# A change to a kernel

A Trainium2 kernel in raw Bass. Each change is traced through the code before it is run; then its result is given, and at the end why.

## The inputs

From the reference program:

~~~python
D_MODEL = 1024
BATCH = 1
SEQ = 256
DEPTH = 2
N_A_LAYERS = DEPTH // 2
N_B_LAYERS = DEPTH - N_A_LAYERS
CONV_WIDTH = 3
D_FF = 2816
N_HEADS = 8
QK_NOPE_DIM = 128
QK_ROPE_DIM = 64
V_HEAD_DIM = 128
Q_LORA_RANK = 512
KV_LORA_RANK = 256
ROPE_THETA = 10000.0
RMS_EPS = 1e-6
Q_BLOCK = 128
DEPTH_2 = 1
GRID_W = 64
CTX_LEN = 256
N_MIXERS = 3
EPS = 1e-6
D_FF_2 = 4 * D_MODEL
N_DIRS = 2
GLA_HEADS = 4
GLA_DK = D_MODEL // 2
GLA_DV = D_MODEL
GLA_HK = GLA_DK // GLA_HEADS
GLA_HV = GLA_DV // GLA_HEADS
GLA_IN = 2 * GLA_DK + 2 * GLA_DV
GLA_GATE_RANK = 16
GLA_TAU = 16.0
GLA_CHUNK = 64
MLSTM_HEADS = 4
MLSTM_INNER = 2 * D_MODEL
MLSTM_HD = MLSTM_INNER // MLSTM_HEADS
MLSTM_QKV_BLOCK = 4
MLSTM_N_BLOCKS = MLSTM_INNER // MLSTM_QKV_BLOCK
MLSTM_CONV = 4
MLSTM_CHUNK = 64
POOL_WINDOWS = (2, 4, 8, 16)
POOL_GROUP = D_MODEL // len(POOL_WINDOWS)
_drawn_inputs = setup_inputs
def setup_inputs(seed=0):
    out = dict(first_inputs(seed))
    for name, value in second_inputs(seed + 1).items():
        if name != "x":
            out[name + "_2"] = value
    return out
def setup_inputs(seed=0):
    import zlib
    import numpy as np
    out = dict(_drawn_inputs(seed))
    spreads = {}
    factors = {'b_mix_norm': 8.0,
     'b_q_norm': 8.0,
     'kv_in_norm': 8.0,
     'kv_norm': 8.0,
     'ffn_norm': 3.268,
     'final_norm': 2.715,
     'ada_b_2': 3.254,
     'norm1_g_2': 6.989,
     'norm2_g_2': 19.681,
     'gla_b_a_2': 6.241,
     'gla_g_head_2': 8.0,
     'final_g_2': 7.732}
    for name, (base, spread) in spreads.items():
        noise = np.random.default_rng([zlib.crc32(name.encode()), seed]).standard_normal(out[name].shape)
        drawn = base * np.exp(spread * noise) if base else spread * noise
        out[name] = jnp.asarray(drawn.astype(out[name].dtype))
    for name, factor in factors.items():
        out[name] = (out[name] * factor).astype(out[name].dtype)
    return out
~~~

## The kernel

This version passes the check below. Parts that the changes do not touch are left out, as marked.

~~~python
from contextlib import ExitStack, contextmanager
import numpy as np
import concourse.bass as bass
from concourse import mybir
F32 = mybir.dt.float32
F32R = mybir.dt.float32r
ALU = mybir.AluOpType
ACT = mybir.ActivationFunctionType
AX = mybir.AxisListType
P = 128
T = 256
D = 1024
DC = D // P
FF = 2816
FC = FF // P
HEADS = 8
HP = HEADS // 2
RQ = 512 // P
RK = 256 // P
GH = 4
CH = 64
# ... lines 22 to 25 left out
INV_TAU = 1.0 / 16.0
RING = 4
LEAD = 3
BLK = 8
# ... lines 30 to 34 left out
VEC = {}
# ... lines 36 to 49 left out
class Counts:
    def __init__(self, eng):
        self.eng, self.n, self.i, self.per, self.start = eng, {}, None, {}, {}
    def value(self, sem, extra=0):
        n = self.n.get(sem.name, 0) + extra
        if self.i is None or not self.per.get(sem.name):
# ... lines 56 to 62 left out
    def take(self, sem, by=1):
        self.n[sem.name] = self.n.get(sem.name, 0) + by
        self.eng.wait_ge(sem, self.value(sem))
    def sig(self, ins, sem, by=1):
        self.n[sem.name] = self.n.get(sem.name, 0) + by
        ins.then_inc(sem, by)
# ... lines 69 to 82 left out
def at(t, k):
    return t[:, k * T:(k + 1) * T] if isinstance(k, int) else t[:, bass.ds(k * T, T)]
def program(nc, stream, xT, ctxT, vec, cst, rot, wa1, wa2, ada, out):
    ctx = ExitStack()
    def sb(name, cols, dt=F32, stack=ctx, rows=P):
        return stack.enter_context(nc.sbuf_tensor(name, [rows, cols], dt))
    with ctx:
# ... lines 90 to 110 left out
        ck = sb("ck", GH * T, F32, stage)
        cval = sb("cval", 2 * D, F32, stage)
        kt = sb("kt", 2 * GH * P, F32, stage)
# ... lines 114 to 157 left out
        zhi = sb("zhi", DC * T, F32R, stage)
        zlo = sb("zlo", DC * T, F32R, stage)
        a32 = sb("a32", DC * T, F32, stage)
        gq = sb("gq", GH * T, F32, stage)
        gk = sb("gk", GH * T, F32, stage)
        gv = sb("gv", 2 * D, F32, stage)
        rsil = sb("rsil", DC * T, F32, stage)
        t1 = sb("t1", T, F32, stage, rows=32)
        za = sb("za", GH * T, F32, stage)
        zm = sb("zm", GH * T, F32, stage)
        pb = sb("pb", GH * (T + 1), F32, stage)
        one_t = sb("one_t", T, F32, stage)
        qd = [sb(f"qd{d}", GH * T, F32, stage) for d in range(2)]
        ki = [sb(f"ki{d}", GH * T, F32, stage) for d in range(2)]
        kw = [sb(f"kw{d}", GH * 2 * CH, F32, stage) for d in range(2)]
        qk = [sb(f"qk{d}", GH * T, F32, stage) for d in range(2)]
        qf = [sb(f"qf{d}", GH * T, F32, stage) for d in range(2)]
# ... lines 175 to 183 left out
        ps = [ctx.enter_context(nc.psum_tensor(f"ps{i}", [P, 512], F32)) for i in range(8)]
        STAT = ps[4]
        named = {}
        def ev(name):
            if name not in named:
                named[name] = ctx.enter_context(nc.semaphore(name))
            return named[name]
# ... lines 191 to 194 left out
        tile_read = ev("tile_read")
        xhi_ready = ev("xhi_ready")
        x_ready = ev("x_ready")
# ... lines 198 to 219 left out
        ones, ident = cst_of("ones"), cst_of("ident")
        block = ctx.enter_context(nc.Block())
        @block.sync
        def _(sp):
            def load_group(first, done):
                for j in range(RING):
                    if done is not None:
                        sp.wait_ge(lo_ready[j], done)
                    sp.dma_start(raw[:, j * D:(j + 1) * D], stream[first + j]).then_inc(raw_ready[j], 16)
# ... lines 229 to 242 left out
        def _(pool):
            c = Counts(pool)
            added = ev("ada_added")
            def weighted(b, scalar, acc):
                dst = ada_acc[:, acc * D:(acc + 1) * D]
# ... lines 248 to 251 left out
                c.sig(pool.tensor_tensor(dst, dst, ada_p[:, :], ALU.add), added)
                c.again(added)
            pool.wait_ge(ev("sc_ready"), 1)
            for s in range(6):
# ... lines 256 to 263 left out
                def two_rows(k, last):
                    for b in range(2):
# ... lines 266 to 269 left out
                        if not last:
                            pool.wait_ge(ev("sc_ready"), 1)
                            pool.dma_start(ada_w[:, b * D:(b + 1) * D], ada[k + (s * DC + b + 2)])\
                                .then_inc(ev(f"ada_ready{b}"), 16)
                with c.loop(DC // 2 - 1, {added: 4 * len(accs), ev("ada_ready0"): 16, ev("ada_ready1"): 16}) as i:
# ... lines 275 to 280 stand in the diff
            tile = [0]
            tiles_per = [0]
            def tile_free(n, lag):
                if c.i is not None:
                    pe.wait_ge(tile_read, c.i * tiles_per[0] + (n - lag + 1))
                elif n - lag + 1 > 0:
                    pe.wait_ge(tile_read, n - lag + 1)
            def slot_of_next_unit():
                u = c.n.get("unit", 0)
                pe.wait_ge(lo_ready[u % RING], c.slot_value(u))
                c.n["unit"] = u + 1
                return u % RING
            def units(n, K, hi, lo, sizes=(BLK,), lag=RING, chunks=None, then=None):
                blk = 0
                for j in range(n):
                    slot = slot_of_next_unit()
                    for b in range(sizes[j % len(sizes)]):
                        t, k = tile[0] + blk // K, blk % K
                        if k == 0:
                            tile_free(t, lag)
                        dst = ps[t % lag][:, 0:T]
                        w = slice(slot * D + b * P, slot * D + (b + 1) * P)
                        if chunks is not None and j == 0:
                            c.take(chunks)
                        pe.matmul(dst, whi[:, w], at(hi, k), start=(k == 0), stop=False)
                        pe.matmul(dst, whi[:, w], at(lo, k), start=False, stop=False)
                        last = pe.matmul(dst, wlo[:, w], at(hi, k), start=False, stop=(k == K - 1))
                        blk += 1
                    c.sig(last, pe_units)
                    if then is not None and j == 0:
                        then()
                tile[0] += blk // K
            def looped(times, n, K, hi, lo, sizes=(BLK,), lag=RING):
                t = tile[0]
                tiles_per[0] = sum(sizes[j % len(sizes)] for j in range(n)) // K
# ... lines 316 to 323 stand in the diff
                        for tk in range(2):
                            t = tile[0] + 2 * pair + tk
                            dst = ps[t % RING][:, :]
                            tok = slice(k * T + tk * P, k * T + (tk + 1) * P)
                            if first:
                                tile_free(t, RING)
                            pe.matmul(dst, hi[:, tok], whi[:, w], start=first, stop=False)
# ... lines 331 to 336 stand in the diff
            roots_besides = [0]
            def stat_of(pieces, width=T):
                c.n["root_ready"] = c.n.get("stat_ready", 0) + roots_besides[0]
                c.again(root_ready)
                for k, piece in enumerate(pieces):
                    last = pe.matmul(STAT[:, 0:width], ones, piece, start=(k == 0), stop=(k == len(pieces) - 1))
                c.sig(last, stat_ready)
# ... lines 344 to 346 left out
            def ada_sums(s, acc, at_col):
                pe.wait_ge(ev("ada_piece"), s + 1)
                for m in range(DC):
                    last = pe.matmul(ps[7][:, at_col * DC + m:at_col * DC + m + 1],
                                     ada_acc[:, acc * D + m * P:acc * D + (m + 1) * P], ones[:, 0:1],
                                     start=True, stop=True)
                last.then_inc(ev("ada_summed"), 1)
            pe.wait_ge(ev("tables"), 32)
            units(3 * DC, DC, xhi, xlo, chunks=x_ready, then=stat)
            units(DC, DC, yhi, ylo, chunks=y_ready)
            units(4, DC, xhi, xlo, chunks=x_ready, then=stat)
# ... lines 358 to 362 left out
            units(4, DC, xhi, xlo, chunks=x_ready, then=stat)
            units(4, DC, ohi, olo, chunks=x_ready)
# ... lines 365 to 375 left out
            def scores(hd):
# ... lines 377 to 379 left out
                for q in range(2):
# ... lines 381 to 384 left out
                    last = pe.matmul(o, qr[:, hd // 2 * T + q * P:hd // 2 * T + (q + 1) * P],
                                     kr[:, hd % 2 * T:hd % 2 * T + keys], start=False, stop=True)
                last.then_inc(ev("scores"), 1)
            def turn(hd):
# ... lines 389 to 391 left out
                for s in range(3):
                    o = hd % 3 * 3 * P + s * P
                    last = pe.transpose(ps[2 + hd % 2][:, s * P:(s + 1) * P], sm[:, o:o + P], ident)
                last.then_inc(ev("turned"), 1)
            x_before = c.n["x_ready"]
            def values(hd):
                pe.wait_ge(ev("turned_read"), hd + 1)
                if hd >= 2:
                    pe.wait_ge(x_ready, x_before + hd - 1)
# ... lines 401 to 417 left out
            units(4, DC, xhi, xlo, chunks=x_ready, then=stat)
# ... lines 419 to 423 left out
            def gate_in(n):
                for k in range(DC):
                    last = pe.matmul(ps[7][0:32, 0:T], wa1s[:, k * 32:(k + 1) * 32], at(a32, k),
                                     start=(k == 0), stop=(k == DC - 1))
                last.then_inc(ev("gate_in"), 1)
            def gate_out(n, d):
                i = 2 * n + d
                pe.wait_ge(ev("gate_in_read"), n + 1)
                if i:
                    pe.wait_ge(ev("gate_read"), i)
                for m in range(GH):
                    last = pe.matmul(ps[5 + m // 2][:, m % 2 * T:(m % 2 + 1) * T],
                                     wa2s[:, (d * GH + m) * P:(d * GH + m + 1) * P], t1[:, :], start=True, stop=True)
                last.then_inc(ev("gate_out"), 1)
# ... lines 438 to 441 left out
            units(8, DC, xhi, xlo, chunks=x_ready)
            gate_in(0)
            gate_out(0, 0)
# ... lines 445 to 475 stand in the diff
                dst = ps[n % 4]
                if n >= 4:
                    pe.wait_ge(ev("gla_masked"), n - 3)
                o = hd * T
                for b in range(2):
                    c0 = 2 * P * b
                    pe.matmul(dst[:, c0:c0 + P], ki[d][:, o + b * P:o + (b + 1) * P],
                              qd[d][:, o + b * P:o + (b + 1) * P], start=True, stop=True)
                    keys = kw[d][:, (hd * 2 + b) * CH:(hd * 2 + b + 1) * CH]
                    if d == 0:
                        pe.matmul(dst[0:CH, c0 + CH:c0 + P], keys, qd[d][:, o + b * P + CH:o + (b + 1) * P],
                                  start=True, stop=True)
                    else:
                        pe.matmul(dst[CH:P, c0:c0 + CH], keys, qd[d][:, o + b * P:o + b * P + CH],
                                  start=True, stop=True)
                k0, q0 = (o, o + P) if d == 0 else (o + P, o)
                pe.matmul(dst[:, P:2 * P], qk[d][:, k0:k0 + P], qk[d][:, q0:q0 + P], start=True, stop=True)\
                    .then_inc(ev("gla_scores"), 1)
            def gla_values(hd):
                pe.wait_ge(ev("gla_masked"), 2 * hd + 2)
# ... lines 496 to 498 left out
                for vc in range(2):
                    o = ps[5 + hd % 2][:, vc * T:(vc + 1) * T]
                    v = hd * T + vc * P
                    pe.matmul(o, state[:, v:v + P], at(qf[0], hd), start=True, stop=False)
                    pe.matmul(o, state[:, GH * T + v:GH * T + v + P], at(qf[1], hd), start=False, stop=False)
                    pe.matmul(o, gv[:, v:v + P], att[:, a0:a0 + T], start=False, stop=False)
                    pe.matmul(o, gv[:, D + v:D + v + P], att[:, a1 + P:a1 + 3 * P], start=False, stop=False)
                    pe.matmul(o[:, P:T], gv[:, D + v:D + v + P], att[:, a0 + T:a0 + 3 * P], start=False, stop=False)
                    last = pe.matmul(o[:, 0:P], gv[:, v:v + P], att[:, a1:a1 + P], start=False, stop=True)
# ... lines 508 to 513 stand in the diff
                if hd + 2 < GH:
                    gla_scores(2 * hd + 4)
# ... lines 516 to 519 left out
            units(DC, DC, zhi, zlo, chunks=y_ready)
            stat()
            units(4, DC, xhi, xlo, chunks=x_ready)
# ... lines 523 to 527 left out
        def _(act):
# ... lines 529 to 531 left out
            def hi(n=1):
                for _ in range(n):
                    u = c.n.get("hi_ready", 0)
                    if u >= UNITS:
                        return
                    s = u % RING
                    landed = 16 * (u // RING + 1)
                    if c.i is not None:
                        landed = c.i * (4 * c.per["hi_ready"]) + landed
                    act.wait_ge(raw_ready[s], landed)
                    if u >= RING:
                        act.wait_ge(pe_units, c.value(hi_ready, 1 - RING))
                    c.sig(act.activation(whi[:, s * D:(s + 1) * D], raw[:, s * D:(s + 1) * D], ACT.Copy), hi_ready)
# ... lines 545 to 557 left out
            def ffn_up(conv):
                base = VEC[conv][0]
                def steps(i, first):
                    for j in range(4):
# ... lines 562 to 576 left out
                        c.sig(act.activation(at(cv, j), U[:, j * (T + 2) + 2:(j + 1) * (T + 2)], ACT.Copy,
                                             scale=vt_col(i * 12 + (base + 3 * j + 2))), tap_ready)
# ... lines 579 to 587 left out
            def resid(units_per, gain, gained=None):
# ... lines 589 to 591 left out
                with c.loop(2, per) as i:
                    for m in range(4):
# ... lines 594 to 596 left out
                        if gain:
                            c.sig(act.activation(at(xhi, i * 4 + m), at(h, i * 4 + m), ACT.Copy,
                                                 scale=vt[:, bass.ds(i * 4 + (VEC[gain][0] + m), 1)]), xhi_ready)
# ... lines 600 to 603 left out
            act.activation(sc[:, :], vt[:, VEC["c"][0]:VEC["c"][0] + 16], ACT.Silu).then_inc(ev("sc_ready"), 1)
# ... lines 605 to 610 left out
            with c.loop(2, {hi_ready: 12, u_ready: 4, tap_ready: 4, y_f32: 4, yhi_ready: 4}) as i:
                for j in range(4):
# ... lines 613 to 615 left out
                    c.sig(act.activation(at(cv, j), U[:, j * (T + 2) + 2:(j + 1) * (T + 2)], ACT.Copy,
                                         scale=vt[:, bass.ds(i * 12 + (VEC["conv_mix"][0] + 3 * j + 2), 1)]), tap_ready)
                    hi()
# ... lines 619 to 621 left out
            c.n["tile_read"] = 3 * DC
# ... lines 623 to 627 left out
            for u in range(4):
                hi()
                for k in range(2 * u, 2 * u + 2):
                    c.sig(act.activation(at(ohi, k), at(h, k), ACT.Copy, scale=col("g_mix1", k)), xhi_ready)
            c.take(tile_read, 2)
            act.activation(ksq[:, :], kf[:, :], ACT.Square).then_inc(ev("kv_squares"), 1)
            hi(4)
# ... lines 635 to 639 left out
            act.activation(khi[:, :], kf[:, :], ACT.Copy).then_inc(ev("khi_ready"), 1)
            act.wait_ge(ev("q_normed"), 1)
# ... lines 642 to 648 stand in the diff
                    for q in range(2):
                        s0 = hd % 3 * 3 * P + q * P
                        s = sm[:, s0:s0 + (q + 1) * P]
                        last = act.activation(s, s, ACT.Exp, bias=mx[:, m0 + 2 + q:m0 + 3 + q],
                                              accum_out=mx[:, m0 + 4 + q:m0 + 5 + q])
                    last.then_inc(ev("exps"), 1)
                if 1 <= hd <= HEADS:
                    g = hd - 1
                    act.wait_ge(ev("turned"), g + 1)
                    if g >= 2:
# ... lines 659 to 677 stand in the diff
                                          bias=col("b_gate", i % 2 * GH + m))
                last.then_inc(ev("gate_abs"), 1)
                act.wait_ge(ev("gate_abs"), i + 1)
                act.activation(za[:, :], za[:, :], ACT.Exp, scale=-1.0).then_inc(ev("gate_exp"), 1)
                act.wait_ge(ev("gate_exp"), i + 1)
# ... lines 683 to 702 stand in the diff
            modulated(xhi)
            hi(8)
# ... lines 705 to 737 stand in the diff
                sqrt_stat(2 * P)
                for vc in range(2):
                    c.take(y_f32)
                    c.sig(act.activation(at(zhi, 2 * hd + vc), at(rsil, 2 * hd + vc), ACT.Copy), yhi_ready)
            resid(1, None)
            sqrt_stat(D)
            modulated(xhi)
            c.n["pe_units"] = UNITS - 2 * MC
            with c.loop(MC // 4, {hi_ready: 4, pe_units: 4, tile_read: 4, y_f32: 4, yhi_ready: 4}) as i:
# ... lines 747 to 750 left out
                for j in range(4):
                    hi()
                    c.take(pe_units)
                    c.sig(act.activation(at(mr, j), ps[j][:, 0:T], ACT.Relu), tile_read)
# ... lines 755 to 757 left out
            def mlp_down(first):
                for m in range(2):
                    hi(4)
                    c.take(tile_read)
                    square(h, first + m, m)
# ... lines 763 to 767 left out
        def _(dve):
            c = Counts(dve)
            tile = [0]
            def lo(n=1):
                for _ in range(n):
                    u = c.n.get("unit", 0)
                    if u >= UNITS:
                        return
                    w = slice(u % RING * D, (u % RING + 1) * D)
                    c.take(hi_ready)
                    dve.tensor_tensor(wlo[:, w], raw[:, w], whi[:, w], ALU.subtract).then_inc(lo_ready[u % RING], 1)
                    c.n["unit"] = u + 1
# ... lines 780 to 782 left out
            def result(n_units, width=T):
                if n_units:
                    c.take(pe_units, n_units)
                tile[0] += 1
                return ps[(tile[0] - 1) % RING][:, 0:width]
# ... lines 788 to 837 left out
                with c.loop(FC // 2 - 1, {hi_ready: 4, "unit": 4, pe_units: 4, tile_read: 4, tap_ready: 4,
                                          conv_ready: 4, sil_ready: 2, y_f32: 2, yhi_ready: 2, y_ready: 2,
                                          seq_dve: 4}) as i:
# ... lines 841 to 847 left out
            def resid(units_per, gain, gate=None, gained=False):
# ... lines 849 to 851 left out
                per = {hi_ready: n, "unit": n, pe_units: n, tile_read: 4, sq_ready: squares, ssum_ready: squares}
                if gain:
                    per |= {xhi_ready: 4, x_ready: 4}
                with c.loop(2, per) as i:
# ... lines 856 to 863 left out
                    for m in range(4):
                        lo(units_per)
                        r, hm = result(units_per), at(h, i * 4 + m)
                        if gate is None:
                            ins = dve.tensor_tensor(hm, r, hm, ALU.add)
                        else:
                            ins = dve.scalar_tensor_tensor(out=hm, in0=r, scalar=mod[:, bass.ds(i * 4 + (gate + m), 1)],
# ... lines 871 to 884 left out
            with c.loop(2, {hi_ready: 12, "unit": 12, pe_units: 12, tile_read: 12, u_ready: 4, tap_ready: 4,
                            y_f32: 4, yhi_ready: 4, y_ready: 4, seq_dve: 8}) as i:
# ... lines 887 to 910 left out
            for u in range(4):
# ... lines 912 to 916 left out
                dst = at(kf, u) if u < RK else at(rt, u - RK)
# ... lines 918 to 928 left out
            for k in range(RK):
                last = dve.scalar_tensor_tensor(out=at(kf, k), in0=at(kf, k), scalar=col("g_kv", k), in1=rk[:, :],
                                                op0=ALU.mult, op1=ALU.mult)
            last.then_inc(ev("kv_normed"), 1)
            dve.wait_ge(ev("khi_ready"), 1)
            dve.tensor_tensor(klo[:, :], kf[:, :], khi[:, :], ALU.subtract).then_inc(ev("kv_latent"), 1)
            reciprocal_root(rq)
            for k in range(RQ):
                last = dve.scalar_tensor_tensor(out=at(cf, k), in0=at(cf, k), scalar=col("g_q", k), in1=rq[:, :],
                                                op0=ALU.mult, op1=ALU.mult)
            last.then_inc(ev("q_normed"), 1)
            dve.wait_ge(ev("chi_ready"), 1)
            dve.tensor_tensor(clo[:, :], cf[:, :], chi[:, :], ALU.subtract).then_inc(ev("q_latent"), 1)
            for u in range(2):
                lo()
                for m in range(4):
                    c.sig(dve.tensor_copy(at(kn, 4 * u + m), result(m == 0)), tile_read)
            lo(2)
            for n in range(2):
                for tk in range(2):
                    c.sig(dve.tensor_copy(vv[:, tk * D + n * 512:tk * D + (n + 1) * 512],
                                          result(2 if n + tk == 0 else 0, 512)), tile_read)
            for u in range(4):
                lo()
                for m in range(2):
                    c.sig(dve.tensor_scalar(at(qn, 2 * u + m), result(m == 0), QK_SCALE, None, ALU.mult), tile_read)
            for u in range(4):
                lo()
                for m in range(2):
                    c.sig(dve.tensor_scalar(at(rt, m), result(m == 0), QK_SCALE, None, ALU.mult), tile_read)
                c.again(tile_read)
                dve.tensor_tensor(at(rt, 2), at(rt, 0), rot_of("cos_q"), ALU.mult)
# ... lines 961 to 967 stand in the diff
                    if hd >= 3:
                        dve.wait_ge(ev("turned"), hd - 2)
                    dve.tensor_tensor(sm[:, s0:s0 + 3 * P], ps[hd % 2][:, 0:3 * P], rot_of("mask_s"), ALU.add)\
                        .then_inc(ev("masked"), 1)
                    dve.wait_ge(ev("masked"), hd + 1)
                    dve.tensor_reduce(mx[:, m0:m0 + 1], sm[:, s0:s0 + P], AX.X, ALU.max)
                    link(dve.tensor_reduce(mx[:, m0 + 1:m0 + 2], sm[:, s0 + P:s0 + 3 * P], AX.X, ALU.max))
                    dve.tensor_scalar(mx[:, m0 + 2:m0 + 4], mx[:, m0:m0 + 2], -1.0, None, ALU.mult)\
                        .then_inc(ev("negmax"), 1)
                if 1 <= hd <= HEADS:
                    g = hd - 1
                    s0, m0 = g % 3 * 3 * P, g % 3 * 8
                    dve.wait_ge(ev("exps"), g + 1)
                    link(dve.reciprocal(mx[:, m0 + 6:m0 + 8], mx[:, m0 + 4:m0 + 6]))
# ... lines 982 to 989 stand in the diff
            reciprocal_root(rstd)
            pads = U[:, :].rearrange("p (j t) -> p j t", t=T + 2)[:, :, 0:2]
# ... lines 992 to 999 stand in the diff
                    if 1 <= k <= DC:
                        c.again(seq_dve, 1 if k < DC else 0)
                        c.sig(dve.tensor_scalar(at(a32, k - 1), at(a32, k - 1), mod[:, s0 + k - 1:s0 + k], None, ALU.add),
                              a_ready)
                    if k >= 2:
                        c.take(xhi_ready)
                        c.sig(dve.tensor_tensor(at(lo_dst, k - 2), at(a32, k - 2), at(xhi if lo_dst is xlo else zhi, k - 2),
                                                ALU.subtract), x_ready)
            def by_head(t, w=T):
                return t[:, :].rearrange("p (m t) -> p m t", t=w)
            def border(first, step, n, width):
                v = by_head(pb, T + 1)[:, :, first:first + step * (n - 1) + 1:step]
                return v.unsqueeze(3).to_broadcast([P, GH, n, width])
            def one_border(first):
# ... lines 1014 to 1019 stand in the diff
                last.then_inc(ev("gate_read"), 1)
                dve.wait_ge(ev("gate_read"), i + 1)
                dve.wait_ge(ev("gate_ln"), i + 1)
                link(dve.tensor_tensor(zm[:, :], zm[:, :], za[:, :], ALU.subtract))
                for m in range(GH):
# ... lines 1025 to 1059 stand in the diff
            link(dve.tensor_tensor(mod[:, 48:64], ps[7][:, 48:64], vt[:, b_ada:b_ada + 16], ALU.add))
            for n, (scale, gain) in enumerate(((8, "g_n1"), (32, "g_n2"), (56, "g_n1"))):
                link(dve.scalar_tensor_tensor(out=gmod[:, n * DC:(n + 1) * DC], in0=mod[:, scale:scale + DC], scalar=1.0,
# ... lines 1063 to 1066 left out
            for k in range(DC):
                ins = dve.scalar_tensor_tensor(out=at(h, k), in0=at(h, k), scalar=col("g_fin1", k), in1=rstd[:, :],
                                               op0=ALU.mult, op1=ALU.mult)
            link(ins)
            reciprocal_root(rstd)
            modulated(h, 0, 0, xlo)
            dve.memset(one_t[:, :], 1.0)
            link(dve.memset(pb[:, :], 0.0))
            for m in range(GH):
                lo()
                c.sig(dve.tensor_scalar(at(gq, m), result(1), GLA_SCALE, None, ALU.mult), tile_read)
            for m in range(GH):
                lo()
                c.sig(dve.tensor_copy(at(gk, m), result(1)), tile_read)
# ... lines 1081 to 1123 stand in the diff
                        dve.wait_ge(ev("state_out"), 1)
                    dve.tensor_copy(kt[:, tk * GH * P:(tk + 1) * GH * P], ps[7][:, :]).then_inc(ev("ctx_turned_read"), 1)
# ... lines 1126 to 1131 stand in the diff
                    dve.wait_ge(ev("gla_out"), n // 2 - 1)
                dve.tensor_tensor(att[:, n % 4 * 3 * P:(n % 4 + 1) * 3 * P], ps[n % 4][:, 0:3 * P],
# ... lines 1134 to 1139 stand in the diff
                    gla_mask(2 * hd + 5)
                reciprocal_root(rstd)
                for vc in range(2):
                    k = 2 * hd + vc
                    tmp = at(zm, vc)
                    ins = dve.scalar_tensor_tensor(out=tmp, in0=ps[5 + hd % 2][:, vc * T:(vc + 1) * T],
                                                   scalar=col("g_head", k), in1=rstd[:, :], op0=ALU.mult, op1=ALU.mult)
                    if vc == 1:
                        ins.then_inc(ev("gla_read"), 1)
# ... lines 1149 to 1155 stand in the diff
                    c.take(yhi_ready)
                    c.sig(dve.tensor_tensor(at(zlo, k), at(rsil, k), at(zhi, k), ALU.subtract), y_ready)
            resid(1, None, gate=2 * DC)
            reciprocal_root(rstd)
            modulated(h, DC, 3 * DC, xlo)
            with c.loop(MC // 4, {hi_ready: 4, "unit": 4, tile_read: 4, y_f32: 4, yhi_ready: 4,
                                  y_ready: 4}) as i:
                def inner_lo(j):
                    c.take(yhi_ready)
                    c.sig(dve.tensor_tensor(at(mlo, i * 4 + j), at(ms, j), at(mhi, i * 4 + j), ALU.subtract), y_ready)
                for j in range(4):
# ... lines 1167 to 1170 left out
                    lo()
# ... lines 1172 to 1174 left out
            def mlp_down(first):
                for m in range(2):
                    lo(4)
                    c.take(pe_units, 4)
                    hm = at(h, first + m)
                    c.sig(dve.scalar_tensor_tensor(out=hm, in0=ps[m][:, 0:T],
                                                   scalar=mod[:, 5 * DC + first + m:5 * DC + first + m + 1]
                                                   if isinstance(first, int) else mod[:, bass.ds(first + (5 * DC + m), 1)],
                                                   in1=hm, op0=ALU.mult, op1=ALU.add), tile_read)
                    add_square(m)
            with c.loop(DC // 2 - 1, {hi_ready: 8, "unit": 8, pe_units: 8, tile_read: 2, sq_ready: 2,
                                      ssum_ready: 2}) as i:
# ... lines 1187 to 1196 left out
def tiles(w, order=None, pad=0):
    K, M = w.shape[0] // P, w.shape[1] // P
# ... lines 1199 to 1204 left out
def wide(w):
    K, M = w.shape[0] // P, w.shape[1] // 512
    return w.reshape(K, P, M, 4, P).transpose(2, 0, 3, 1, 4).reshape(-1, P, P)
def lay_out(a):
# ... lines 1209 to 1221 left out
    parts = [
# ... lines 1223 to 1275 left out
~~~

## The check

Each version is built for the chip and then run in the instruction-level simulator with its race detector on. The run must end, and the outputs must be finite and agree with the reference within bounds. A version can fail by a data race, a semaphore race, a deadlock, NaN or inf, wrong values, a read of memory that it has not written, or a refusal by the build. The simulator fills memory that was never written with NaN and refuses most reads of bytes that still belong to an earlier tile.

## Change 1, to the kernel above

~~~diff
--- before.py
+++ after.py
@@ -275,6 +275,24 @@
                     two_rows(i * 2, False)
                 two_rows(DC - 2, True)
                 pool.engine_nop().then_inc(ev("ada_piece"), 1)
+            def by_head(t):
+                return t[:, :].rearrange("p (m t) -> p m t", t=T)
+            def times(t, factor):
+                return pool.tensor_tensor(t, t, factor, ALU.mult)
+            for d in range(2):
+                n = 4 * d
+                pool.wait_ge(ev("factors"), n + 1)
+                times(qd[d][:, :], gq[:, :])
+                times(ki[d][:, :], gk[:, :])
+                pool.wait_ge(ev("factors"), n + 2)
+                first, second = (gk, gq) if d == 0 else (gq, gk)
+                times(by_head(qk[d])[:, :, 0:P], by_head(first)[:, :, 0:P])
+                times(by_head(qk[d])[:, :, P:T], by_head(second)[:, :, P:T])
+                pool.wait_ge(ev("factors"), n + 3)
+                times(kw[d][:, :].rearrange("p (m c t) -> p m c t", m=GH, c=2),
+                      gk[:, :].rearrange("p (m c t) -> p m c t", m=GH, c=4)[:, :, d::2, :])
+                pool.wait_ge(ev("factors"), n + 4)
+                times(qf[d][:, :], gq[:, :]).then_inc(ev("decayed"), 1)
         @block.tensor
         def _(pe):
             c = Counts(pe)
@@ -316,8 +334,8 @@
                 with c.loop(times, {"unit": n, pe_units: n}):
                     units(n, K, hi, lo, sizes, lag)
                 tile[0] = t + times * tiles_per[0]
-            def moving(parts, hi, lo):
-                for unit in parts:
+            def moving(parts, hi, lo, then=None):
+                for j, unit in enumerate(parts):
                     slot = slot_of_next_unit()
                     for half, (k, pair, first, final) in enumerate(unit):
                         w = slice(slot * D + half * 512, slot * D + (half + 1) * 512)
@@ -331,6 +349,8 @@
                             pe.matmul(dst, lo[:, tok], whi[:, w], start=False, stop=False)
                             last = pe.matmul(dst, hi[:, tok], wlo[:, w], start=False, stop=final)
                     c.sig(last, pe_units)
+                    if then is not None and j == 2:
+                        then()
                 tile[0] += 4
             V_PARTS = [[(2 * j % DC + b, j // 4, 2 * j % DC + b == 0, 2 * j % DC + b == DC - 1) for b in range(2)]
                        for j in range(8)]
@@ -445,31 +465,12 @@
             moving(V_PARTS, xhi, xlo)
             stat()
             units(8, DC, xhi, xlo)
-            c.take(x_ready, 8)
-            units(4, DC, zhi, zlo)
             gate_out(0, 1)
+            units(4, DC, zhi, zlo, chunks=x_ready)
             gate_in(1)
-            moving(V_PARTS, zhi, zlo)
-            for d in range(2):
-                gate_out(1, d)
+            moving(V_PARTS, zhi, zlo, lambda: gate_out(1, 0))
+            gate_out(1, 1)
             pe.wait_ge(tile_read, tile[0])
-            for d in range(2):
-                pe.wait_ge(ev("ctx_decayed"), d + 1)
-                for tk in range(2):
-                    if 2 * d + tk:
-                        pe.wait_ge(ev("ctx_turned_read"), 2 * d + tk)
-                    for m in range(GH):
-                        o = (d * GH + m) * T + tk * P
-                        last = pe.transpose(ps[7][:, m * P:(m + 1) * P], a32[:, o:o + P], ident)
-                    last.then_inc(ev("ctx_turned"), 1)
-                pe.wait_ge(ev("ctx_turned_read"), 2 * d + 2)
-                for m in range(GH):
-                    dst = ps[2 * d + m // 2][:, m % 2 * T:(m % 2 + 1) * T]
-                    for tk in range(2):
-                        last = pe.matmul(dst, kt[:, (tk * GH + m) * P:(tk * GH + m + 1) * P],
-                                         cval[:, tk * D + m * T:tk * D + (m + 1) * T], start=(tk == 0), stop=(tk == 1))
-                last.then_inc(ev("state_out"), 1)
-            pe.wait_ge(ev("state_read"), 2)
             pe.wait_ge(ev("decayed"), 2)
             def gla_scores(n):
                 hd, d = n // 2, n % 2
@@ -508,6 +509,24 @@
                 last.then_inc(ev("gla_out"), 1)
             for n in range(4):
                 gla_scores(n)
+            for d in range(2):
+                pe.wait_ge(ev("ctx_decayed"), d + 1)
+                pe.wait_ge(ev("gla_masked"), 4)
+                for tk in range(2):
+                    if 2 * d + tk:
+                        pe.wait_ge(ev("ctx_turned_read"), 2 * d + tk)
+                    for m in range(GH):
+                        o = (d * GH + m) * T + tk * P
+                        last = pe.transpose(ps[7][:, m * P:(m + 1) * P], a32[:, o:o + P], ident)
+                    last.then_inc(ev("ctx_turned"), 1)
+                pe.wait_ge(ev("ctx_turned_read"), 2 * d + 2)
+                for m in range(GH):
+                    dst = ps[2 * d + m // 2][:, m % 2 * T:(m % 2 + 1) * T]
+                    for tk in range(2):
+                        last = pe.matmul(dst, kt[:, (tk * GH + m) * P:(tk * GH + m + 1) * P],
+                                         cval[:, tk * D + m * T:tk * D + (m + 1) * T], start=(tk == 0), stop=(tk == 1))
+                last.then_inc(ev("state_out"), 1)
+            pe.wait_ge(ev("state_read"), 2)
             for hd in range(GH + 1):
                 if hd < GH:
                     gla_values(hd)
@@ -642,7 +661,7 @@
             act.activation(chi[:, :], cf[:, :], ACT.Copy).then_inc(ev("chi_ready"), 1)
             hi(12)
             c.n["tile_read"] += 8 + 4 + 16
-            for hd in range(HEADS + 2):
+            for hd in range(HEADS + 3):
                 if hd < HEADS:
                     act.wait_ge(ev("negmax"), hd + 1)
                     m0 = hd % 3 * 8
@@ -659,19 +678,23 @@
                         act.wait_ge(ev("head_out"), g - 1)
                     act.activation(pt[:, g % 2 * 3 * P:(g % 2 + 1) * 3 * P], ps[2 + g % 2][:, 0:3 * P], ACT.Copy)\
                         .then_inc(ev("turned_read"), 1)
-                if hd >= 2:
-                    g = hd - 2
+                if hd >= 3:
+                    g = hd - 3
                     act.wait_ge(ev("head_out"), g + 1)
                     c.sig(act.activation(at(ohi, g), ps[5 + g % 2][:, 0:T], ACT.Copy), xhi_ready)
             resid(1, "g_ffn1")
             sqrt_stat(D)
             ffn_up("conv1")
             resid(3, None, "g_fin1")
-            def modulated(dst):
+            def modulated(dst, beside=False):
                 for k in range(DC):
+                    if beside and k % 2:
+                        hi()
                     c.take(a_ready)
                     c.sig(act.activation(at(dst, k), at(a32, k), ACT.Copy), xhi_ready)
             def log_gate(i):
+                if i in (1, 2):
+                    act.wait_ge(ev("factors"), 4 * i)
                 act.wait_ge(ev("gate_out"), i + 1)
                 for m in range(GH):
                     last = act.activation(at(za, m), ps[5 + m // 2][:, m % 2 * T:(m % 2 + 1) * T], ACT.Abs,
@@ -683,20 +706,20 @@
                 act.activation(za[:, :], za[:, :], ACT.Ln, bias=1.0).then_inc(ev("gate_ln"), 1)
             def by_head(t, w=T):
                 return t[:, :].rearrange("p (m t) -> p m t", t=w)
-            def decays(d):
+            def decays(d, part):
                 s = INV_TAU if d == 0 else -INV_TAU
-                n = 4 * d
-                act.wait_ge(ev("expo"), n + 1)
-                act.activation(qd[d][:, :], za[:, :], ACT.Exp, scale=s)
-                act.activation(ki[d][:, :], za[:, :], ACT.Exp, scale=-s).then_inc(ev("factors"), 1)
-                act.wait_ge(ev("expo"), n + 2)
-                act.activation(by_head(qk[d])[:, :, 0:P], by_head(zm)[:, :, 0:P], ACT.Exp, scale=-INV_TAU)
-                act.activation(by_head(qk[d])[:, :, P:T], by_head(zm)[:, :, P:T], ACT.Exp, scale=INV_TAU)\
-                    .then_inc(ev("factors"), 1)
-                act.wait_ge(ev("expo"), n + 3)
-                act.activation(kw[d][:, :], za[:, 0:GH * 2 * CH], ACT.Exp, scale=-s).then_inc(ev("factors"), 1)
-                act.wait_ge(ev("expo"), n + 4)
-                act.activation(qf[d][:, :], zm[:, :], ACT.Exp, scale=s).then_inc(ev("factors"), 1)
+                act.wait_ge(ev("expo"), 4 * d + part + 1)
+                if part == 0:
+                    act.activation(qd[d][:, :], za[:, :], ACT.Exp, scale=s)
+                    last = act.activation(ki[d][:, :], za[:, :], ACT.Exp, scale=-s)
+                elif part == 1:
+                    act.activation(by_head(qk[d])[:, :, 0:P], by_head(zm)[:, :, 0:P], ACT.Exp, scale=-INV_TAU)
+                    last = act.activation(by_head(qk[d])[:, :, P:T], by_head(zm)[:, :, P:T], ACT.Exp, scale=INV_TAU)
+                elif part == 2:
+                    last = act.activation(kw[d][:, :], za[:, 0:GH * 2 * CH], ACT.Exp, scale=-s)
+                else:
+                    last = act.activation(qf[d][:, :], zm[:, :], ACT.Exp, scale=s)
+                last.then_inc(ev("factors"), 1)
             sqrt_stat(D)
             act.wait_ge(ev("var_ready"), 1)
             c.sig(act.activation(root[:, :], at(sq, 0), ACT.Sqrt, scale=1.0 / D, bias=EPS), root_ready)
@@ -705,33 +728,40 @@
             c.take(tile_read, 8)
             act.wait_ge(ev("gate_in"), 1)
             act.dma_start(a32[:, :], ctxT).then_inc(ev("ctx_loaded"), 16)
+            hi(2)
             log_gate(0)
-            hi(4)
+            hi(2)
             act.wait_ge(ev("ctx_loaded"), 16)
             for k in range(DC):
+                if k % 2 == 0:
+                    hi()
                 square(a32, k, k)
-            hi(4)
             sqrt_stat(D)
-            modulated(zhi)
-            c.take(tile_read, 4)
-            for m in range(DC):
+            modulated(zhi, True)
+            c.n["tile_read"] += 4
+            for m in range(4, DC):
                 hi()
-                c.take(tile_read)
-                act.activation(at(rsil, m), at(rsil, m), ACT.Silu).then_inc(ev("rsil_ready"), 1)
-            decays(0)
-            hi(4)
+                decays(0, m - 4)
+            hi(2)
             log_gate(1)
-            hi(4)
-            decays(1)
-            hi(4)
-            c.take(tile_read, 8)
-            for d in range(2):
-                if d:
-                    act.wait_ge(ev("factors"), 8 + d)
-                log_gate(2 + d)
+            hi(2)
+            for part in range(4):
+                hi()
+                decays(1, part)
+            hi()
+            log_gate(2)
+            hi(2)
+            def ctx_factors(d):
                 act.wait_ge(ev("expo"), 9 + d)
-                act.activation(a32[:, d * GH * T:(d + 1) * GH * T], za[:, :], ACT.Exp, scale=-INV_TAU if d == 0 else INV_TAU)\
-                    .then_inc(ev("factors"), 1)
+                act.activation(a32[:, d * GH * T:(d + 1) * GH * T], za[:, :], ACT.Exp,
+                               scale=-INV_TAU if d == 0 else INV_TAU).then_inc(ev("factors"), 1)
+            ctx_factors(0)
+            hi()
+            act.wait_ge(ev("factors"), 9)
+            log_gate(3)
+            ctx_factors(1)
+            c.take(tile_read, 16)
+            act.activation(rsil[:, :], rsil[:, :], ACT.Silu).then_inc(ev("rsil_ready"), 1)
             for hd in range(GH):
                 act.wait_ge(ev("gla_out"), hd + 1)
                 act.activation(osq[:, :], ps[5 + hd % 2][:, :], ACT.Square).then_inc(ev("gla_squares"), 1)
@@ -961,7 +991,7 @@
                 link(dve.tensor_tensor(at(rt, 3), at(rt, 1), rot_of("sin_q"), ALU.mult))
                 dve.tensor_tensor(at(qr, u), at(rt, 2), at(rt, 3), ALU.add).then_inc(ev("queries"), 1)
                 dve.wait_ge(ev("queries"), u + 1)
-            for hd in range(HEADS + 2):
+            for hd in range(HEADS + 3):
                 if hd < HEADS:
                     s0, m0 = hd % 3 * 3 * P, hd % 3 * 8
                     dve.wait_ge(ev("scores"), hd + 1)
@@ -982,8 +1012,8 @@
                     dve.tensor_scalar(sm[:, s0:s0 + P], sm[:, s0:s0 + P], mx[:, m0 + 6:m0 + 7], None, ALU.mult)
                     dve.tensor_scalar(sm[:, s0 + P:s0 + 3 * P], sm[:, s0 + P:s0 + 3 * P], mx[:, m0 + 7:m0 + 8], None,
                                       ALU.mult).then_inc(ev("weights"), 1)
-                if hd >= 2:
-                    g = hd - 2
+                if hd >= 3:
+                    g = hd - 3
                     c.take(xhi_ready)
                     c.sig(dve.tensor_tensor(at(olo, g), ps[5 + g % 2][:, 0:T], at(ohi, g), ALU.subtract), x_ready)
             resid(1, "g_ffn1")
@@ -992,8 +1022,10 @@
             link(dve.memset(pads, 0.0))
             ffn_up("conv1")
             resid(3, None, gained=True)
-            def modulated(src, g0, s0, lo_dst):
+            def modulated(src, g0, s0, lo_dst, beside=False):
                 for k in range(DC + 2):
+                    if beside and k % 2 and k < DC:
+                        lo()
                     if k < DC:
                         c.sig(dve.scalar_tensor_tensor(out=at(a32, k), in0=at(src, k), scalar=gmod[:, g0 + k:g0 + k + 1],
                                                        in1=rstd[:, :], op0=ALU.mult, op1=ALU.mult), seq_dve)
@@ -1014,6 +1046,8 @@
                 return by_head(pb, T + 1)[:, :, first:first + 1].to_broadcast([P, GH, T])
             def log_decay(i, bank0=5):
                 dve.wait_ge(ev("gate_abs"), i + 1)
+                if i in (1, 2):
+                    dve.wait_ge(ev("factors"), 4 * i)
                 for m in range(GH):
                     last = dve.tensor_scalar(at(zm, m), ps[bank0 + m // 2][:, m % 2 * T:(m % 2 + 1) * T],
                                              col("b_gate", i % 2 * GH + m), 0.0, ALU.add, ALU.min)
@@ -1025,35 +1059,24 @@
                     last = dve.tensor_tensor_scan(out=pb[:, m * (T + 1) + 1:(m + 1) * (T + 1)], data0=one_t[:, :],
                                                   data1=at(zm, m), initial=0.0, op0=ALU.mult, op1=ALU.add)
                 link(last)
-            def chunks(t, n, w):
+            def chunks(t, n):
                 return t.rearrange("p (m c t) -> p m c t", m=GH, c=n)
-            def decays(d):
-                n = 4 * d
+            def decays(d, part):
                 sums = by_head(pb, T + 1)[:, :, 1 - d:T + 1 - d]
                 by_chunk = sums.rearrange("p m (c t) -> p m c t", t=CH)
-                dve.tensor_tensor(chunks(za[:, :], 4, CH), by_chunk, border(CH * d, CH, 4, CH), ALU.subtract)\
-                    .then_inc(ev("expo"), 1)
-                dve.tensor_tensor(by_head(zm), sums, one_border(P), ALU.subtract)\
-                    .then_inc(ev("expo"), 1)
-                dve.wait_ge(ev("factors"), n + 1)
-                dve.tensor_tensor(chunks(za[:, 0:GH * 2 * CH], 2, CH), by_chunk[:, :, d::2, :],
-                                  border(CH, P, 2, CH), ALU.subtract).then_inc(ev("expo"), 1)
-                dve.tensor_tensor(qd[d][:, :], qd[d][:, :], gq[:, :], ALU.mult)
-                dve.tensor_tensor(ki[d][:, :], ki[d][:, :], gk[:, :], ALU.mult)
-                dve.wait_ge(ev("factors"), n + 2)
-                if d == 0:
-                    dve.tensor_copy(by_head(zm), sums).then_inc(ev("expo"), 1)
+                if part == 0:
+                    ins = dve.tensor_tensor(chunks(za[:, :], 4), by_chunk, border(CH * d, CH, 4, CH), ALU.subtract)
+                elif part == 1:
+                    ins = dve.tensor_tensor(by_head(zm), sums, one_border(P), ALU.subtract)
+                elif part == 2:
+                    dve.wait_ge(ev("factors"), 4 * d + 1)
+                    ins = dve.tensor_tensor(chunks(za[:, 0:GH * 2 * CH], 2), by_chunk[:, :, d::2, :],
+                                            border(CH, P, 2, CH), ALU.subtract)
                 else:
-                    dve.tensor_tensor(by_head(zm), sums, one_border(T),
-                                      ALU.subtract).then_inc(ev("expo"), 1)
-                first, second = (gk, gq) if d == 0 else (gq, gk)
-                dve.tensor_tensor(by_head(qk[d])[:, :, 0:P], by_head(qk[d])[:, :, 0:P], by_head(first)[:, :, 0:P], ALU.mult)
-                dve.tensor_tensor(by_head(qk[d])[:, :, P:T], by_head(qk[d])[:, :, P:T], by_head(second)[:, :, P:T], ALU.mult)
-                dve.wait_ge(ev("factors"), n + 3)
-                dve.tensor_tensor(chunks(kw[d][:, :], 2, CH), chunks(kw[d][:, :], 2, CH),
-                                  chunks(gk[:, :], 4, CH)[:, :, d::2, :], ALU.mult)
-                dve.wait_ge(ev("factors"), n + 4)
-                dve.tensor_tensor(qf[d][:, :], qf[d][:, :], gq[:, :], ALU.mult).then_inc(ev("decayed"), 1)
+                    dve.wait_ge(ev("factors"), 4 * d + 2)
+                    ins = (dve.tensor_copy(by_head(zm), sums) if d == 0 else
+                           dve.tensor_tensor(by_head(zm), sums, one_border(T), ALU.subtract))
+                ins.then_inc(ev("expo"), 1)
             dve.wait_ge(ev("ada_summed"), 8)
             b_ada = VEC["b_ada"][0]
             dve.tensor_tensor(mod[:, 0:48], ps[7][:, 0:48], vt[:, b_ada:b_ada + 48], ALU.add)
@@ -1081,43 +1104,47 @@
             dve.wait_ge(ev("gate_in"), 1)
             dve.tensor_copy(t1[:, :], ps[7][0:32, 0:T]).then_inc(ev("gate_in_read"), 1)
             clear_sum()
-            lo(4)
+            lo(2)
             log_decay(0)
+            lo(2)
             for k in range(DC):
+                if k % 2 == 0:
+                    lo()
                 add_square(k)
-            lo(4)
             for n in range(2):
                 for tk in range(2):
                     c.sig(dve.tensor_copy(gv[:, tk * D + n * 512:tk * D + (n + 1) * 512],
                                           result(8 if n + tk == 0 else 0, 512)), tile_read)
             reciprocal_root(rstd)
-            modulated(a32, 2 * DC, 6 * DC, zlo)
+            modulated(a32, 2 * DC, 6 * DC, zlo, True)
             for m in range(DC):
+                c.sig(dve.tensor_copy(at(rsil, m), result(1)), tile_read)
+                if m >= 4:
+                    lo()
+                    decays(0, m - 4)
+            for m in range(GH):
+                c.sig(dve.tensor_copy(at(ck, m), result(1)), tile_read)
                 lo()
-                c.sig(dve.tensor_copy(at(rsil, m), result(1)), tile_read)
-            decays(0)
-            for m in range(GH):
-                lo()
-                c.sig(dve.tensor_copy(at(ck, m), result(1)), tile_read)
-            log_decay(1)
+                if m == 1:
+                    log_decay(1)
             dve.wait_ge(ev("gate_in"), 2)
             dve.wait_ge(ev("gate_out"), 2)
             dve.tensor_copy(t1[:, :], ps[7][0:32, 0:T]).then_inc(ev("gate_in_read"), 1)
-            lo(4)
-            decays(1)
-            lo(4)
-            for n in range(2):
-                for tk in range(2):
-                    c.sig(dve.tensor_copy(cval[:, tk * D + n * 512:tk * D + (n + 1) * 512],
-                                          result(8 if n + tk == 0 else 0, 512)), tile_read)
-            for d in range(2):
+            for part in range(4):
+                lo()
+                decays(1, part)
+            lo()
+            def ctx_exponents(d):
                 log_decay(2 + d)
                 sums = by_head(pb, T + 1)[:, :, 1 - d:T + 1 - d]
                 dve.tensor_tensor(by_head(za), sums, one_border(T if d == 0 else 0),
                                   ALU.subtract).then_inc(ev("expo"), 1)
+            def ctx_keys(d):
                 w = slice(d * GH * T, (d + 1) * GH * T)
                 dve.wait_ge(ev("factors"), 9 + d)
                 dve.tensor_tensor(a32[:, w], a32[:, w], ck[:, :], ALU.mult).then_inc(ev("ctx_decayed"), 1)
+            def ctx_state(d):
+                w = slice(d * GH * T, (d + 1) * GH * T)
                 for tk in range(2):
                     dve.wait_ge(ev("ctx_turned"), 2 * d + tk + 1)
                     if d:
@@ -1126,6 +1153,14 @@
                 dve.wait_ge(ev("state_out"), d + 1)
                 dve.tensor_copy(state[:, w.start:w.start + 512], ps[2 * d][:, :])
                 dve.tensor_copy(state[:, w.start + 512:w.stop], ps[2 * d + 1][:, :]).then_inc(ev("state_read"), 1)
+            ctx_exponents(0)
+            lo(3)
+            ctx_keys(0)
+            for n in range(2):
+                for tk in range(2):
+                    c.sig(dve.tensor_copy(cval[:, tk * D + n * 512:tk * D + (n + 1) * 512],
+                                          result(8 if n + tk == 0 else 0, 512)), tile_read)
+            ctx_exponents(1)
             def gla_mask(n):
                 dve.wait_ge(ev("gla_scores"), n + 1)
                 if n >= 4:
@@ -1134,6 +1169,9 @@
                                   cst_of("mask_b" if n % 2 else "mask_f"), ALU.mult).then_inc(ev("gla_masked"), 1)
             for n in range(4):
                 gla_mask(n)
+            ctx_keys(1)
+            ctx_state(0)
+            ctx_state(1)
             for hd in range(GH):
                 if hd + 2 < GH:
                     gla_mask(2 * hd + 4)
@@ -1149,7 +1187,7 @@
                         dve.wait_ge(ev("gla_read"), hd + 1)
                     else:
                         link(ins)
-                    dve.wait_ge(ev("rsil_ready"), k + 1)
+                    dve.wait_ge(ev("rsil_ready"), 1)
                     c.sig(dve.tensor_tensor(at(rsil, k), at(rsil, k), tmp, ALU.mult), y_f32)
                 for vc in range(2):
                     k = 2 * hd + vc
~~~

### Trace

1. Hunks in order.
   - Pool gains products on qd, ki, qk, kw, qf, waiting on `factors` and signalling `decayed`.
   - PE `moving` gains `then`, called after unit 2. The gate_out order changes: (0,1) moves before the ctx key units, and (1,0) goes inside the ctx values. The ctx transposes and state matmuls move after the first four `gla_scores`.
   - ACT: the attention loop lags by 3; `log_gate` waits on `factors` for i in 1, 2; `decays` is split in parts; Silu becomes one instruction over rsil.
   - DVE: the same lag of 3; `log_decay` waits; `decays` keeps only exponents; `ctx_*` is split; the rsil wait becomes 1.

2. Attention lag. ACT copies `ps[5 + g % 2]` for g = hd-3, in turn hd = 3..10, and DVE subtracts from the same bank. Does PE's `values(hd)` for head g+2 wait for the reads of g? The line `pe.wait_ge(x_ready, x_before + hd - 1)` for hd >= 2 needs hd-1 olo results, so head 2 needs g = 0 done.
   ACT in turn 3 first waits `negmax` 4, exps, then `turned` 3, then for g=2 `head_out` >= 1, and copies pt. Then it takes g=0 with `head_out` >= 1. PE must deliver scores(3) and turn(2) before values(2), or block. Under the old lag, turn 2 on ACT needed `negmax` 3, `turned` 2, `head_out` 1.
   PE's loop over heads is left out. If it runs scores(hd), turn(hd-1), values(hd-2), then at turn 4 it has issued scores(4) and turn(3) before values(2). ACT turn 3 needs scores(3), turn(2) and values(0), all earlier. DVE turn 3 needs `turned` >= 1 for hd=3, `exps` 3 and xhi. No cycle arises in that order.
   At the other end g=7 is handled at hd=10, and `range(HEADS + 3)` ends at 10. The counts of xhi_ready and x_ready stay 8.

3. sm, mx and pt reuse under the lag. These slots are hd % 3, guarded by `turned` and `exps`, and the reads of g = hd-1 are unchanged. Only ohi/olo copies moved later, and the pt guard `head_out` >= g-1 is unchanged. This closes.

4. Pool legality. All operands are SBUF F32: qd, ki, qk, kw, qf, gq, gk. None is PSUM, and GpSimd cannot access PSUM by the Trainium skill's PSUM page. `[:, :, d::2, :]` of the (m c t) view with c=4 selects 2 chunks, giving [P,4,2,64], and the kw view has the same shape. `times` inside the pool block has its own name. ada pieces finish early: `ada_piece` 6 needs no later engine, so Pool reaches the new code.

5. Pool's inputs. Who writes qd before `factors` n+1? ACT part 0 writes qd, then ki, with the increment on ki. ACT is a strict FIFO, but is the first write complete at the increment? The old DVE code read qd after the same single increment, and FIFO engine instructions complete in order. gq and gk are written by DVE at `result(1)` copies, early. Pool waits only `factors`. ACT part 0 waits `expo` 1, which DVE issues after the gq and gk copies in its queue and after `link`s; ACT's increment follows it. Ordered through DVE's own increments.

6. `factors` as a counter. Increments come from ACT alone: decays(0) gives 1..4, decays(1) 5..8, ctx_factors 9, 10. In code order: decays(0) parts 0..3 at m = 4..7, log_gate(1), decays(1), log_gate(2), ctx_factors(0) (9), log_gate(3), ctx_factors(1) (10). One engine signals, so each value names one event. `decayed` from Pool gives 1 and 2; PE waits 2.
   Pool's own chain: qd is multiplied once, and no Pool instruction reads another's output. The last instruction increments `decayed` for the whole set. Does it cover the earlier ones? The GPSIMD page says completion gates whoever waits on that instruction's semaphore, and that consecutive Pool instructions are no barrier between cores; each core runs its share in order, and instruction N+1 completes only when all eight cores finish, each having finished its share of N. So the final increment covers earlier writes, core by core.

7. `expo` from DVE: parts 0..3 for d=0 give 1..4, d=1 gives 5..8, ctx gives 9, 10. ACT waits 4d+part+1 and 9+d, which matches.
   Buffer reuse: za part 0 (expo 1) is written by DVE while ACT last read or wrote za in log_gate(0) (`gate_ln` 1 waited in log_decay(0)). Part 2 rewrites za after `factors` 4d+1. Part 3 rewrites zm after `factors` 4d+2. log_gate(1) on ACT writes za after `factors` 4, so kw's read by ACT of part 2 is done. log_decay(1) writes zm after `factors` 4, when ACT's qf read of zm is over. It writes pb after: part 3's DVE read of pb precedes it, but by a link? Between them stand the `gate_read` and `gate_ln` waits and the link on zm; the DVE reads of pb by part 3 signal `expo` 4, ACT waits on it before `factors` 4, and DVE waits `factors` 4. Ordered.

8. log_gate(2) and log_decay(2) wait for `factors` 8, the same way. For i=3: ACT waits `factors` 9 itself, so za read by ctx_factors(0) is done. DVE's log_decay(3) writes zm: last reader is DVE's scan in log_decay(2), linked. It writes pb: last read by ctx_exponents(0)'s subtract, which signals expo 9, and DVE waits `factors` 9 in ctx_keys(0) before. Ordered. za is written by ctx_exponents(1) after `gate_ln` 4, and after ACT's Abs that followed factors 9.
   log_gate(1) also overwrites za while DVE's earlier za reads at zm subtract(0) are linked before expo 1. Ordered.

9. ACT's wait for ctx_factors writing a32. a32 holds modulated context, read by ACT zhi copies, DVE zlo subtractions and PE `gate_in(1)`. ctx_factors(0) writes a32[0:1024] after expo 9, which follows log_decay(2), which follows `gate_abs` 3, after `gate_out` 3 = gate_out(1,0), after PE's gate_in(1). PE runs in order, so the gate_in(1) read is complete. zlo subtractions precede on DVE with x_ready. Good. Loading a32 by `act.dma_start` after gate_in 1 is unchanged.

10. Gate PSUM banks. gate_out writes ps[5], ps[6]; gate_out(0,1) has i=1 and waits `gate_read` 1, i.e. log_decay(0), done early in DVE; and ACT's Abs precedes by `gate_abs`, which log_decay waits. It uses t1 with `gate_in_read` 1. DVE overwrites t1 after `gate_out` 2. gate_out(1,0) waits `gate_in_read` 2 and `gate_read` 2, inside moving after unit 2. gate_out(1,1) waits `gate_read` 3.
    Is ps[4] or ps[7] in play? gate_in writes ps[7] after units; `gate_in(1)` overwrites ps[7] after gate_in_read 1 through gate_out(0,0). Fine.

11. Does the PE order deadlock? PE: gv values (8 units), stat, 8 rsil units, gate_out(0,1), 4 ctx key units with `chunks=x_ready`, gate_in(1), 8 ctx value units with gate_out(1,0) after unit 2.
    Let hi and lo counts start from the gv units. DVE before modulated: lo 2 + 2 + 4 (even k) = 8; the old was also 8 (4+4). The gq, gk copies took one lo each. ACT: hi 2+2+4 = 8, same. modulated beside: 4 each (k = 1,3,5,7) for both: `k % 2 and k < DC` on DVE gives 1,3,5,7. Then DVE rsil m=4..7 lo: 4 more. ACT the same 4. Total in this region: 8+4+4 = 16 units, against the old 8+8 = 16.
    Then ACT hi(2), log_gate(1), hi(2): 4. DVE: 4 lo over the ck copies. Then 4 in the decays parts on both; then ACT hi(), log_gate(2), hi(2), ctx_factors(0), hi(): 4; DVE lo(), ctx_exponents(0), lo(3): 4. Old after rsil: ACT 4+4+4 = 12, DVE 4+4+4 = 12. Equal.

12. Hand run of the slots. Let U0 be the first gv unit's index for PE, with units prepared ahead by LEAD. Say hi/lo run a units ahead; at log_gate(0) the old sequence has `tile_read` take of 8 then 4 hi. Suppose LEAD=3 lead: after gq, gk taken, 8 units consumed by PE and 8+3 prepared. Then gv needs 8: prepared 11 → need 16; 8 los bring 19, three into rsil. modulated brings 23: 7 of rsil's 8. PE's rsil unit m needs slot lo m+1. DVE: rsil m = 0..3 copies need PE units 0..3, prepared. lo at m=4 follows `result` of m=4 prepared already (7). Unit 7 is prepared by that first lo. Good; PE goes through units 0..6.
    hi on ACT waits pe_units of u-4+1: for the hi during modulated, raising prepared from 19 to 23, unit index 22 overwrites slot of 18, so PE must have done 19: rsil units 0..2. PE's rsil units need `tile_free` with lag 4: rsil tile t reuses the bank of t-4, needing tile_read of gv copies for all four, which DVE issued before modulated. rsil units 0..2 use banks of gv 0..2. PE also passes `stat()` first: its squares were made before. So PE can do three rsil units while DVE is in modulated. Fourth rsil also free. No block.

13. Then decays(0) on ACT at m=4: hi for u=23 needs PE units 20 done (rsil 0..3), whose tile frees come from gv. DVE at m=4: `result` of rsil 4 needs PE tile 4, freed by the copy of rsil 0. DVE then lo takes hi_ready of u=23, ACT gives that after modulated. DVE decays(0,0) → expo 1; ACT part 0 → factors 1. m=5: hi u=24 needs PE 21 = rsil 4. DVE m=6: lo; part 2 waits factors 1. Part 3 waits factors 2. ACT part 3 waits expo 4. No cycle.
    PE after rsil 7: gate_out(0,1), then ctx keys with chunks. Prepared 27 after that: rsil ends at 24, so three ctx keys are ready.

14. `units(4, DC, zhi, zlo, chunks=x_ready)` takes x_ready once per k of unit 0: 8 takes as blocks b = 0..7, against the old `take(x_ready, 8)`. The `sizes` default is BLK = 8, so K = DC = 8 gives 8 blocks for j=0. The count of 8 matches. The hi and lo at column k are each ready by the k-th.

15. Ctx keys region. DVE: m=0 copies, lo (u=27, needs hi), m=1 copies, lo (u=28), log_decay(1): waits `gate_abs` 2 and `factors` 4. ACT: hi(2) gives u=27, 28: 27 needs PE 24 = all rsil; 28 needs PE 25 = ctx key 0, free by rsil copies. Then log_gate(1) waits `gate_out` 2, before on PE. Then hi(2): u=29, 30 needing PE 27. DVE m=2 needs ck 2, prepared. Then t1 waits `gate_in` 2 after four ck units (28 prepared by u=27). Good.
    gate_in(1) writes ps[7], and reads a32: DVE's final adds are covered by x_ready 8.

16. Ctx values. 31 prepared; units 28..35 are ctx values. `moving` order: V_PARTS unit j holds pair j//4; units 0..3 accumulate pair 0 and 4..7 pair 1. gate_out(1,0) after unit 2 (index 30, prepared: 31 units = 0..30). It waits `gate_in_read` 2, issued before any decays(1) lo, and `gate_read` 2. ACT decays(1): hi u=31 needs PE 28 = ctx value unit... count 28 done means through ck 3. u=32 needs ctx value 0, u=33 value 1, u=34 value 2. In DVE: lo after. Tile 0 of pair 0 needs banks freed from ck copies. Fine. pe_units of unit 2 is signalled before `then()`.
    The interleaving of an open accumulation in ps[0..3] with gate_out start=True in ps[5], ps[6] is a different bank, so the PSUM page's zero region does not touch it.
    Then hi u=35 needs PE 32 = value unit 3, which follows gate_out(1,0): not blocked. log_gate(2) needs gate_out 3. Then hi(2): u=36, 37 needing PE 33, 34: values 4, 5; pair 1 tiles use other banks `t % RING`. tile_free of all four from ck. Good. u=38 needs PE 35, value 6. Value 7 needs u=35 in DVE's lo() before ctx_exponents(0). Fine. The units 36..38 are for later.

17. `ctx_exponents(0)`, ACT order: log_gate(2), hi(2), ctx_factors(0) waits expo 9; DVE: lo(), log_decay(2), expo 9, lo(3) takes u=36..38. No cycle. ctx_keys(0) waits factors 9. log_gate(3) needs gate_out 4, after PE's value 7 and `gate_read` 3 (log_decay(2)). DVE then cval copies need pe_units, then log_decay(3) waits gate_abs 4. ACT's log_gate(3) does not need tile_read. Fine.

18. tile_read bookkeeping on ACT: the old took 8 (gq, gk), 4, then 8 one by one, then 8: 20 beyond. The new adds 4 and takes 16: gv 4, rsil 8, ck 4, cval 4 = 20. Equal. The one rsil Silu runs after the wait for cval's copies, so all rsil copies are finished. `rsil_ready` 1 is then waited in each k. Does ACT's wait for cval depend on ACT? DVE's cval precedes ctx_exponents(1); no cycle.

19. Scores before the state. PE waits `tile_read` tile[0], `decayed` 2, then gla_scores 0..3 into ps[0..3], then state into ps[2d], ps[2d+1] after `gla_masked` 4, so masks have read them. DVE order: gla_mask 0..3, ctx_keys(1), ctx_state(0), ctx_state(1). PE d=0 transposes into ps[7] need `ctx_decayed` 1 and `gla_masked` 4. ps[7] was last read by the t1 copy, ordered by gate_in_read 2. For d=1 `ctx_decayed` 2 comes from ctx_keys(1) before ctx_state. Good. Later gla_scores(4) writes ps[0] after gla_masked and `state_read` 2. gla_values uses ps[5], ps[6] last read by log_decay(3), before the masks on DVE, and by ACT's Abs before gate_abs 4. ps[0..3] cval reads end at tile_read.

20. Storage aliasing: att, state and kt might share space with buffers whose lives changed; the declarations of att and state are left out. kt, ck, cval stand in `stage`, separate from qd and the rest in print. hi/lo counts on mod buffers agree.

21. DVE and Pool overlap of gq: gq and gk are only read after. DVE no longer touches qd, and PE reads after `decayed` 2. ACT's decays(1) writes other d buffers. gk is also read by Pool while nothing writes it. A Pool product in flight on qd[0] and ACT write of ki[0] are ordered by factors 1. A DVE two-input op contending for the port only stalls.

22. Weighing. Counts, banks, slots and buffer reuse all close on printed lines. The riskiest access is the ctx state's use of ps[0..3] after the first scores, closed by `pe.wait_ge(ev("gla_masked"), 4)`; next is the rewrite of zm and za by the next gate while exponents are being read, closed by the `factors` waits of 4 and 8. Remaining doubt lies in the race detector's view of Pool's single `decayed` increment and in left-out lines of the attention loop. The forecast is a pass.

Verdict before the run: it passes the check (chance of passing: 77 in 100).

### Result

The version deadlocked.

~~~text
DeadlockException: Deadlock detected!
simulate(): machine quiescent with 30 timeline(s) still parked — deadlock:
  core 0 I-4004: parked on SemWait { wait: SyncWait { sync_type: semaphore, id: 108, ant_name: Some("lo_ready3"), wait_mode: sem_ge_imm, wait_value: Some(54), wait_reg: None }, receive_overhead_ns: 12 }
  core 0 I-6580: parked on SemWait { wait: SyncWait { sync_type: semaphore, id: 125, ant_name: Some("a_ready"), wait_mode: sem_ge_imm, wait_value: Some(9), wait_reg: None }, receive_overhead_ns: 8 }
  core 0 I-679: parked on SemWait { wait: SyncWait { sync_type: semaphore, id: 138, ant_name: Some("factors"), wait_mode: sem_ge_imm, wait_value: Some(1), wait_reg: None }, receive_overhead_ns: 35 }
[cut]
~~~

## Trying a fix

The message, cut after three waits, shows `a_ready` at 9, `lo_ready3` at 54 and `factors` at 1. The first `modulated` gives eight `a_ready`, so the ninth is the first of `modulated(zhi, True)` on ACT. ACT waits for it at k = 0, before its first beside `hi()` at k = 1. DVE issues it in iteration k = 1, but only after the added `lo()`, whose `c.take(hi_ready)` needs that `hi()`. Both engines have handed out equally many units before, so no spare exists. PE then lacks the next `lo_ready`, and Pool its first factor. The fault is the pair of odd-k calls. The repair can put ACT's `hi()` ahead of the `a_ready` that DVE's `lo()` delays. Even k on ACT does so, keeps four calls, and leaves DVE's order alone.

~~~diff
--- before.py
+++ after.py
@@ -689,5 +689,5 @@
             def modulated(dst, beside=False):
                 for k in range(DC):
-                    if beside and k % 2:
+                    if beside and k % 2 == 0:
                         hi()
                     c.take(a_ready)
~~~

ACT now converts a unit at k = 0, 2, 4, 6, each needing only the `a_ready` that DVE signals before its `lo()` at k = 1, 3, 5, 7. The four units need PE no further than the third rsil unit, already prepared. Counts stay equal, and the later turns of hi, lo, gates and exponents close when followed. Remaining risk: the first run never reached Pool's products, the early scores or storage whose declarations are left out. Chance of passing: 80 in 100.

The patched version passed the check.

The run confirms the crossed waits of `hi()` and `lo()` inside the second `modulated`, and that the products, early scores and late state pass the simulator's check; it tests no hunk alone, and the patched version was not run on a chip. The patch cures the fault: all four calls stay interleaved, and no hunk is given up. That both engines held equal counts on entry rests partly on left-out lines. DVE's `lo()` could instead move behind its `a_ready` signal.

## Why change 1 failed

In a loop that two engines share with a lag, a wait may not stand in front of the signal that the other engine needs before it can satisfy that wait. The rule comes from the code: DVE's iteration k signals column k - 1. Before the change, `hi(4)` and `lo(4)` stood outside `modulated`, so neither wait could split the exchange. The Trainium skill's debugging page lists unsatisfiable semaphore waits as a cause of hangs, so a chip would hang too.

The trace in hindsight. Step 12 went wrong. It asked whether ACT's `hi` inside `modulated` could get past `pe_units` and whether PE could run its `rsil` units, then closed with "No block". It never asked whether DVE's `lo()` and ACT's `c.take(a_ready)` wait on each other.

Step 11 matched totals ("modulated beside: 4 each"), which says nothing about position within an iteration. Step 1 omitted the `beside` hunks altogether, and step 14 assumed that every column gets ready.

The printed code showed it: `if 1 <= k <= DC` stands below the inserted `lo()`. Step 12's own count of 19 prepared units on both sides left the first `lo()` no slack. Step 12 also names the first gv unit as its start and then counts from gq. Step 22 then said that counts and slots all close, and put the remaining doubt on Pool's `decayed` increment and the attention loop, where the fault was not. The patched version changes neither of those two. Step 3 also puts `pt` in slots of `hd % 3`, while the code uses `g % 2`; this has no part in the deadlock.

To carry over. When ring work is interleaved into a loop that two engines run as a software pipeline, step both engines through the first trips in order, with the pipeline's lag. Equal totals per loop do not show that no wait stands in front of something that its own signal needs.
